# A change to a kernel

A Trainium2 kernel in Tile. Each change is traced through the code before it is run; then its result is given, and at the end why.

## The inputs

From the reference program:

~~~python
D_MODEL = 1024
BATCH = 1
SEQ = 512
DEPTH = 2
CHUNK = 64
N_MIXERS = 2
N_MAMBA = (DEPTH + 1) // 2
N_RWKV = DEPTH // 2
N_VRES = max(N_RWKV - 1, 0)
D_FF = 2816
FFN_HALF = 0.5
NORM_EPS = 1e-6
N_NORMS = 6
M_EXPAND = 2
M_D_INNER = M_EXPAND * D_MODEL
M_HEADDIM = 64
M_HEADS = M_D_INNER // M_HEADDIM
M_GROUPS = 8
M_HPG = M_HEADS // M_GROUPS
M_D_STATE = 128
M_D_CONV = 4
M_CONV_DIM = M_D_INNER + 2 * M_GROUPS * M_D_STATE
M_D_IN_PROJ = M_D_INNER + M_CONV_DIM + M_HEADS
M_DT_MIN = 0.001
M_DT_MAX = 0.1
M_NORM_EPS = 1e-5
R_HEAD = 64
R_HEADS = D_MODEL // R_HEAD
R_DECAY_LORA = 64
R_AAA_LORA = 64
R_MV_LORA = 32
R_GATE_LORA = 128
R_N_SHIFT = 6
R_LNX_EPS = 64e-5
R_L2_EPS = 1e-12
kernel_name = "hybrid_mamba2_rwkv7_macaron_sandwich"
_first_inputs = setup_inputs
_narrow_inputs = setup_inputs
~~~

The reference program's inputs, by name, type and shape:

~~~text
x: float32 [1, 512, 1024]
norms: float32 [2, 6, 1024]
ffn_w_in: float32 [2, 2, 1024, 5632]
ffn_w_out: float32 [2, 2, 2816, 1024]
m_in_proj: float32 [1, 1024, 6176]
m_conv_w: float32 [1, 4, 4096]
m_conv_b: float32 [1, 4096]
m_dt_bias: float32 [1, 32]
m_A_log: float32 [1, 32]
m_D: float32 [1, 32]
m_norm_w: float32 [1, 2048]
m_out_proj: float32 [1, 2048, 1024]
r_mix: float32 [1, 6, 1024]
r_w_rkv: float32 [1, 3, 1024, 1024]
r_w_o: float32 [1, 1024, 1024]
r_w0: float32 [1, 1024]
r_w1: float32 [1, 1024, 64]
r_w2: float32 [1, 64, 1024]
r_a0: float32 [1, 1024]
r_a1: float32 [1, 1024, 64]
r_a2: float32 [1, 64, 1024]
r_v0: float32 [0, 1024]
r_v1: float32 [0, 1024, 32]
r_v2: float32 [0, 32, 1024]
r_g1: float32 [1, 1024, 128]
r_g2: float32 [1, 128, 1024]
r_k_k: float32 [1, 1024]
r_k_a: float32 [1, 1024]
r_r_k: float32 [1, 16, 64]
r_lnx_w: float32 [1, 1024]
r_lnx_b: float32 [1, 1024]
~~~

## The kernel

This version passes the check below. Parts that the changes do not touch are left out, as marked.

~~~python
from contextlib import ExitStack
from itertools import chain
import numpy as np
import concourse.bass as bass
import concourse.bacc as bacc
import concourse.tile as tile
from concourse import mybir
from concourse.bass_utils import run_bass_kernel_spmd
F32 = mybir.dt.float32
F32R = mybir.dt.float32r
I32 = mybir.dt.int32
AF = mybir.ActivationFunctionType
ALU = mybir.AluOpType
ORDERED = {mybir.EngineType.Activation, mybir.EngineType.DVE, mybir.EngineType.Pool}
PSUM = bass.MemoryType.PSUM
DRAM = bass.MemoryType.DRAM
P = 128
T = 512
HT = 256
HALF = (slice(0, 256), slice(256, 512))
SLAB = 1024
D = 1024
KD = D // P
DFF = 2816
KF = DFF // P
EPS = 1e-6
# ... lines 27 to 49 left out
NP = 8
SQ = 8
S0 = "ttxxx"
S1 = "xxt"
SEQ = "s00ezN1x11NN10x110nxN00n0111222tt22NNx02x"
FIRST = "KlGlVltioHHtGGKziiGzK"
UNIT = "aagagahakkgaahtgkazvtaaoza"
UNIT_F = "afkkaghakgafgfhfafgfaavoafzttaaza"
DECAY = float(np.exp(-0.5))
REPS = 64e-5
def step(g, n=1):
# ... lines 61 to 68 stand in the diff
        self.pos = 0
        self.lo_eng = nc.vector
# ... lines 71 to 77 stand in the diff
    def _raw(self, i):
        ap = self.aps[i]
        n = ap.shape[-1]
# ... lines 81 to 107 stand in the diff
            made = i, self._parts(i, *t, self.nc.vector)
            yield
        self._send(*made)
        yield
    def _send(self, i, parts):
        for z, d in zip(parts, self.kept[i]):
            self.nc.sync.dma_start(d, z.bitcast(F32))
    def pause_after(self, n):
# ... lines 116 to 128 stand in the diff
        i = self.pos
        self.pos += 1
        self.prefetch(i)
        return self.parts[i]
class Stage:
    TAIL = 4
    def __init__(self, t, gi, scale):
# ... lines 136 to 152 stand in the diff
    def early(self, hf):
        return iter(())
# ... lines 155 to 164 stand in the diff
        for hf in range(2):
            for k in range(KD):
                self.pre_x(hf, k)
            self.ready(hf)
            for _ in self.head(hf):
                pass
    def add(self, hf, k, z):
        h = self.t.h[k][:, HALF[hf]]
        self.t.tt(h, h, z, ALU.add, self.nc.gpsimd if k % 2 else self.nc.vector)
    def body(self, nxt):
        raise NotImplementedError
class Trunk:
    def __init__(self, ctx, tc, ins, out, plan=("ffn0", "mamba", "ffn1", "ffn2", "rwkv", "ffn3")):
        nc = self.nc = tc.nc
        self.tc, self.ins = tc, ins
        self.const = ctx.enter_context(tc.tile_pool(name="const", bufs=1))
        self.small = ctx.enter_context(tc.tile_pool(name="small", bufs=4))
        self.ps = ctx.enter_context(tc.tile_pool(name="ps", bufs=8, space=PSUM))
# ... lines 183 to 197 stand in the diff
        self.cst = self.const.tile([P, C_END], F32, tag="cst", name="cst")
        nc.scalar.dma_start(self.vec[:, :V_CW], ins["vec"][:, :V_CW])
        for hf in range(2):
            self.stream.load_ahead(hf + 1)
            for k in range(KD):
                nc.sync.dma_start(self.h[k][:, HALF[hf]], x[:, k, HALF[hf]])
        self.stream.load_ahead(4)
        nc.sync.dma_start(self.cst, ins["cst"])
        nc.sync.dma_start(self.vec[:, V_CW:], ins["vec"][:, V_CW:])
        self.ident = self.cst[:, C_ID:C_ID + P]
        self.ones = self.cst[:, C_ONE:C_ONE + P]
        self.tri = self.cst[:, C_TRI:C_TRI + P]
        self.fill = iter(())
        self.new_rs()
        first = stages[0]
        first.start()
        for i, st in enumerate(stages):
            st.body(stages[i + 1] if i + 1 < len(stages) else Output(self, out))
    def slot(self, name, dtype=F32):
        return self.slots.tile([P, T], dtype, tag="s", name=name)
    def bank(self, name):
        return self.ps.tile([P, T], F32, tag="ps", name=name)
    def mm(self, out, lhsT, rhs, start, stop=True):
        self.nc.tensor.matmul(out, lhsT, rhs, start=start, stop=stop, skip_group_check=True)
    def mm3(self, out, w, x, start, stop):
        self.mm(out, w[0], x[0], start, False)
        self.mm(out, w[0], x[1], False, False)
        self.mm(out, w[1], x[0], False, stop)
    def parts(self, t):
        hh, hl = self.slot("hh", F32R), self.slot("hl", F32R)
        self.nc.scalar.copy(hh, t)
        self.nc.vector.tensor_tensor(out=hl, in0=t, in1=hh.bitcast(F32), op=ALU.subtract)
        return hh, hl
    def tt(self, out, a, b, op, eng=None):
        (eng or self.nc.vector).tensor_tensor(out=out, in0=a, in1=b, op=op)
    def stt(self, out, a, s, b, op0, op1):
        self.nc.vector.scalar_tensor_tensor(out=out, in0=a, scalar=s, in1=b, op0=op0, op1=op1)
    def rsqrt(self, y, x):
        for _ in self.rsqrt_steps(y, x):
            step(self.fill)
# ... lines 238 to 244 stand in the diff
        self.tt(t, g, g, ALU.mult)
        self.stt(t, t, -3.562951, x, ALU.mult, ALU.mult)
        self.stt(g, t, 1.50227, g, ALU.add, ALU.mult)
        yield
        self.tt(t, g, g, ALU.mult)
        self.stt(t, t, 64.0 / 9.0, x, ALU.mult, ALU.mult)
        yield
        self.stt(t, t, -10.0 / 3.0, t, ALU.add, ALU.mult)
        self.stt(y, t, 5.0, g, ALU.add, ALU.mult)
        yield
    def new_rs(self):
        self.rs_bank = self.bank("rs_bank")
    def row_sums(self, ssq, nb, acc=None):
        acc = self.rs_bank if acc is None else acc
        for b in range(nb):
# ... lines 260 to 270 stand in the diff
        rb = self.rs_bank[:, HT:] if rb is None else rb
        for b in range(nb):
            self.mm(rb[:, b * P:(b + 1) * P], r[:, b:b + 1].broadcast_to([P, P]), self.ident, start=(b == 0))
        return rb
    def squares(self, hf, step, eng=None):
        res = []
        for k in range(KD):
            s2, h = self.slot("sq")[:, :HT], self.h[k][:, HALF[hf]]
            if k % 2 and not eng:
                self.tt(s2, h, h, ALU.mult)
            else:
                self.nc.scalar.square(s2, h)
            if k % step:
                self.tt(res[-1], res[-1], s2, ALU.add, eng or (self.nc.vector if hf else self.nc.gpsimd))
# ... lines 285 to 291 stand in the diff
        deep = tail == 8 < nk
        whole = wide or not (side or deep)
        place, pairs, banks = {}, {}, []
        def by_tile(ms):
            for m in ms:
                b = self.bank(f"acc{m}")
                banks.append(b)
                for hf in range(2):
                    place[hf, m] = b[:, HALF[hf]]
        def by_half(hf, mps):
            for mp in mps:
                b = pairs[hf, mp] = self.bank(f"acc{hf}{mp}")
                for j in range(2):
                    place[hf, 2 * mp + j] = b[:, HALF[j]]
        if whole:
            by_tile(range(2 * len(mps)))
        else:
            for hf in range(1 if side else 2):
                by_half(hf, mps)
        one_half = bool(side) and not wide
        side = side or iter(())
        def cols(m, k):
            c = (k % 2 * 4 + m % 4 if wide else m) * P
            return slice(c, c + P)
        def mm(hf, m, k, w, x):
            c = cols(m, k)
            self.mm3(place[hf, m], [a[:, c] for a in w], [a[:, HALF[hf]] for a in x],
                     k == 0 and (hf, m // 2) in pairs and m % 2 == 0, k == nk - 1)
        def mm_all(m, k, w, x):
            c = cols(m, k)
            self.mm3(banks[m], [a[:, c] for a in w], x, k == 0, k == nk - 1)
        slab = lambda k: self.stream.get() if k % 2 == 0 or not wide else ws[-1]
        ws, xs = [], []
        order = ExitStack()
        if wide:
            order.enter_context(self.tc.manual_schedule(engines=ORDERED))
        for k in range(nk):
            if deep and k == nk - tail:
                self.stream.pause_after(tail)
            if not deep or k < nk - tail:
                ws.append(slab(k))
            xs.append(get(k))
            if k < nk - tail:
                for m in range(2 * len(mps)):
                    if whole:
                        mm_all(m, k, ws[-1], xs[-1])
                    else:
# ... lines 339 to 344 stand in the diff
                    step(side)
        for _ in side:
            pass
        order.close()
        def products(hf, ms):
            for m in ms:
                for k in range(nk - tail, nk):
                    mm(hf, m, k, ws[k], xs[k])
        def across(hf, mps, ks=range(0 if wide else nk - tail, nk)):
            for k in ks:
                if k == len(ws):
                    ws.append(slab(k))
                for mp in mps:
                    for m in (2 * mp, 2 * mp + 1):
                        mm(hf, m, k, ws[k], xs[k])
        tg, sqs = [[], []], [None, None]
        def square(sq, hf, m):
            nc.scalar.square(sq[:, HALF[m % 2]], place[hf, m])
        def squared(hf, mp, sq=None):
            if sq is None:
# ... lines 365 to 371 left out
            if mp:
                self.tt(sq, sqs[hf], sq, ALU.add, eng)
            if mp == 3:
                self.tt(sq[:, HALF[0]], sq[:, HALF[0]], sq[:, HALF[1]], ALU.add)
# ... lines 376 to 379 left out
        def scale_tile(hf, m):
            if m % 2 == 0:
                tg[hf].append(self.slot("tg"))
            g = self.vec[:, gi * 8 + m:gi * 8 + m + 1]
            nc.vector.tensor_scalar(out=tg[hf][m // 2][:, HALF[m % 2]], in0=place[hf, m], scalar1=g, scalar2=None,
                                    op0=ALU.mult)
        def evac(hf, mp):
            squared(hf, mp)
            scaled(hf, mp)
# ... lines 389 to 395 stand in the diff
                v = tg[hf][mp].rearrange("p (j t) -> p j t", j=2)
                self.tt(v, v, rb.unsqueeze(1).broadcast_to([P, 2, HT]), ALU.mult)
            times(0)
            if last:
                times(1)
            yield
            for mp in range(4):
                for k in (2 * mp, 2 * mp + 1):
                    nxt.add(hf, k, tg[hf][mp][:, HALF[k % 2]])
                if mp < 3 - last:
                    times(mp + 1 + last)
                for k in (2 * mp, 2 * mp + 1):
                    nxt.pre_x(hf, k)
                yield
            yield from nxt.early(hf)
        def run(ops):
            for i in ops:
# ... lines 413 to 416 left out
                elif i in "012":
                    nxt.pair(int(i))
                elif i in "st":
                    self.stream.lo_eng = nc.vector if i == "s" else nc.gpsimd
                    self.stream.parts_ahead(len(self.stream.parts) - self.stream.pos + 1)
                    self.stream.lo_eng = nc.vector
                else:
                    if i == "N":
                        self.fill = xa
                    step({"x": xa, "y": xb, "q": pb}.get(i, nb))
                    self.fill = iter(())
        with self.tc.manual_schedule(engines=ORDERED):
            if wide:
# ... lines 430 to 435 left out
                self.stream.pause_after(nk // 2)
# ... lines 437 to 441 left out
                for i in range(4):
                    across(1, (2,), range(i * nk // 4, (i + 1) * nk // 4))
# ... lines 444 to 447 left out
                self.stream.parts_ahead(4)
                evac(1, 3)
            else:
                if one_half:
                    by_half(1, mps)
                for mp in range(4):
                    if deep and mp % 2 == 0:
                        across(0, (mp, mp + 1))
                    elif tail < min(nk, 8):
# ... lines 457 to 473 left out
                for mp in range(4):
                    if deep:
                        for i in range(2):
                            ks = nk - tail + 4 * i
# ... lines 478 to 483 left out
                        if mp == 2:
                            self.stream.resume()
                            self.stream.hold = True
                            xa, xb, pb, nb = nxt.mixing(0), nxt.mixing(1), nxt.products(), norm(1)
# ... lines 488 to 492 left out
            self.stream.hold = True
            if deep:
                with self.tc.manual_schedule(engines=ORDERED | {mybir.EngineType.PE}):
                    run(SEQ)
                    for i in range((nxt.HEAD + nxt.MORE) // 2):
                        while nxt.done[i] < KD:
                            nxt.pair(i)
                    for _ in chain(xa, nb, xb, pb):
                        pass
            else:
                ha, nb = nxt.head(0), norm(1)
                step(na)
                nxt.ready(0)
                step(ha, 2)
                step(nb)
                step(ha, 2)
                step(nb)
                for _ in range(5):
                    step(ha)
                    step(nb)
                rows = next(iter(nxt.rows), iter(()))
                step(rows)
                self.stream.prefetch(self.stream.pos)
                nxt.ready(1)
                hb = nxt.head(1)
                step(hb, 5)
                step(rows)
                for _ in hb:
                    pass
            if not deep:
                self.stream.hold = False
                self.stream.prefetch()
    def proj(self, outs, x, t0, n, m=P, step=P, first=True, side=None):
        for k in range(KD):
            for o, w, c in outs:
                self.mm3(o, [a[:, c + k * step: c + k * step + m] for a in w], [a[:, t0:t0 + n] for a in x[k]],
                         first and k == 0, k == KD - 1)
            if side and k in (3, 7):
                next(side, None)
class Output(Stage):
    def __init__(self, t, out):
        self.t, self.nc, self.rows = t, t.nc, []
        self.o = out.rearrange("p (k t) -> p k t", k=KD)
    def add(self, hf, k, z):
        self.t.tt(z, z, self.t.h[k][:, HALF[hf]], ALU.add, self.nc.gpsimd if k % 2 else self.nc.vector)
        (self.nc.scalar if hf and k % 2 == 0 else self.nc.sync).dma_start(self.o[:, k, HALF[hf]], z)
    def pre_x(self, hf, k):
        pass
    def ready(self, hf):
        pass
    def head(self, hf):
# ... lines 544 to 552 stand in the diff
            self.hw = [t.stream.get() for _ in range(2 * self.HEAD)]
            self.hb, self.hid = [], {}
        banks = [t.bank("head") for _ in range(self.HEAD)]
        self.hb.append(banks)
        for k in range(KD):
            for j in range(self.HEAD):
                for i in range(2):
                    ms = slice(k * P, (k + 1) * P)
                    t.mm3(banks[j][:, HALF[i]], [a[:, ms] for a in self.hw[2 * j + i]],
                          [a[:, HALF[hf]] for a in self.x[k]], k == 0 and i == 0, k == KD - 1)
            yield
    def start(self):
        t = self.t
        t.stream.hold = True
        self.hb, self.hid, self.hw = [[t.bank("head") for _ in range(self.HEAD)] for _ in HALF], {}, []
        def tile(hf, m):
            for k in range(KD):
                t.mm3(self.hb[hf][m // 2][:, HALF[m % 2]], [a[:, k * P:(k + 1) * P] for a in self.hw[m]],
                      [a[:, HALF[hf]] for a in self.x[k]], k == 0 and m % 2 == 0, k == KD - 1)
        for hf in range(2):
            for k in range(KD):
                self.pre_x(hf, k)
                if hf == 0 and k in (1, 7):
                    self.hw.append(t.stream.get())
            for m in range(2):
                tile(hf, m)
        for m in range(2, 2 * self.HEAD):
            self.hw.append(t.stream.get())
            for hf in range(2):
                tile(hf, m)
        self.ready(0)
        self.ready(1)
        t.stream.hold = False
# ... lines 586 to 600 stand in the diff
                self.gate(j, HALF[hf], HT, [b[:, HALF[0]], b[:, HALF[1]]])
        def between():
            step(self.rows[1])
            yield
            gates(0)
            yield
            yield
            step(self.rows[1])
            gates(1)
# ... lines 610 to 630 stand in the diff
        return [ins["mdt"]] + [ins["min"][j] for j in range(48)] + [ins["mout"][j] for j in range(16)]
    def head(self, hf):
        t = self.t
        if hf == 0:
            self.hw = [t.stream.get() for _ in range(4)]
            self.dtb, self.xb, self.hb = t.bank("dt"), t.bank("x0"), []
        b = t.bank("head")
        self.hb.append(b)
        for k in range(KD):
            x = [a[:, HALF[hf]] for a in self.x[k]]
            t.mm3(self.dtb[:MH, HALF[hf]], [a[:, k * MH:(k + 1) * MH] for a in self.hw[0]], x,
                  k == 0 and hf == 0, k == KD - 1)
            for i in range(2):
                t.mm3(b[:, HALF[i]], [a[:, k * P:(k + 1) * P] for a in self.hw[1 + i]], x,
                      k == 0 and i == 0, k == KD - 1)
            t.mm3(self.xb[:, HALF[hf]], [a[:, k * P:(k + 1) * P] for a in self.hw[3]], x,
                  k == 0 and hf == 0, k == KD - 1)
            yield
    def softplus(self, out, x, n):
        t, nc = self.t, self.nc
        sm = lambda nm: t.small.tile([P, P], F32, tag="sp_" + nm, name=nm, bufs=1)[:, :n]
        e, s, q, p = sm("e"), sm("s"), sm("q"), sm("p")
        t.stt(e, x, -1.0, x, ALU.mult, ALU.max)
        nc.scalar.activation(e, e, AF.Exp, scale=-1.0)
        nc.vector.tensor_scalar(out=s, in0=e, scalar1=2.0, scalar2=None, op0=ALU.add)
# ... lines 656 to 659 left out
        for d in (15, 13, 11, 9, 7, 5, 3):
            t.stt(p, p, 1.0 / d, q, ALU.add, ALU.mult)
        t.stt(p, p, 1.0, s, ALU.add, ALU.mult)
        nc.vector.tensor_scalar(out=e, in0=x, scalar1=0.0, scalar2=None, op0=ALU.max)
        t.stt(out, p, 2.0, e, ALU.mult, ALU.add)
    def body(self, nxt):
        t, nc = self.t, self.nc
        vec, rs = t.vec, self.rs
        sm = lambda nm: t.small.tile([P, P], F32, tag="m_" + nm, name=nm, bufs=1)
        rows_d = t.dram.tile([2, MH, T], F32, tag="mrows", name="mrows")
        yn_d = t.dram.tile([2 * MG, P, T], F32, tag="myn", name="myn")
# ... lines 671 to 673 left out
        def conv(raws):
            a = [t.slot("conv") for _ in raws]
            w = lambda ti, j: vec[:, V_CW + ti * 4 + j: V_CW + ti * 4 + j + 1]
            for z, (raw, ti) in zip(a, raws):
                nc.scalar.activation(z, raw, AF.Identity, scale=w(ti, 3), bias=vec[:, V_CB + ti: V_CB + ti + 1])
            yield
            for z, (raw, ti) in zip(a, raws):
                for s in (1, 2, 3):
                    t.stt(z[:, s:], raw[:, :T - s], w(ti, 3 - s), z[:, s:], ALU.mult, ALU.add)
            yield
            for z in a:
                nc.scalar.activation(z, z, AF.Silu)
            yield a
        def scaled(bank):
            r = t.slot("raw")
            t.tt(r, bank, rs, ALU.mult)
            return r
        def start():
            yield
            step(self.rows[1])
            yield
            nc.scalar.activation(ea[:, :MH], vec[:, V_AL:V_AL + MH], AF.Exp)
            step(self.rows[1])
            dtr = t.slot("dtr")[:MH]
            t.tt(dtr, self.dtb[:MH], rs[:MH], ALU.mult)
            nc.vector.tensor_scalar(out=dtr, in0=dtr, scalar1=vec[:MH, V_DT:V_DT + 1], scalar2=None, op0=ALU.add)
            raw0 = [t.slot("raw") for _ in range(2)]
            for i in range(2):
                for hf in range(2):
                    t.tt(raw0[i][:, HALF[hf]], self.hb[hf][:, HALF[i]], rs[:, HALF[hf]], ALU.mult)
# ... lines 704 to 711 left out
            t.stt(c4(da), c4(dt), -1.0, ea[:, :MH].unsqueeze(1).broadcast_to([P, 4, MH]), ALU.mult, ALU.mult)
# ... lines 713 to 727 left out
            t.tt(ee, pa[:, P:2 * P], acum, ALU.subtract)
            nc.scalar.activation(ee, ee, AF.Exp)
            nc.scalar.activation(eend, pa[:, P:2 * P], AF.Exp)
            load(0)
# ... lines 732 to 736 left out
            xf = next(xc)
            for z in zs:
                nc.scalar.activation(z, z, AF.Silu)
            yield bcf + xf + zs
        rows, erows = {}, {}
        def load(g):
            rows[g], erows[g] = [], []
            for h in range(4 * g, 4 * g + 4):
                for i, lst in ((0, rows), (1, erows)):
                    lst[g].append(t.slot("row"))
                    nc.sync.dma_start(lst[g][-1], rows_d[i, h:h + 1, :].broadcast_to([P, T]))
        def ssd(g, Bf, Cf, x0, x1, z0, z1):
            heads = range(4 * g, 4 * g + 4)
            hs = slice(4 * g, 4 * g + 4)
            rw, er = rows.pop(g), erows.pop(g)
# ... lines 752 to 755 left out
            for c in range(4):
                cs = slice(c * P, (c + 1) * P)
                t.mm(pcb[:, cs], Bf[:, cs], Cf[:, cs], c == 0)
            bt, cb = t.slot("bt"), t.slot("cb")
            nc.scalar.copy(bt, pb)
# ... lines 761 to 763 left out
            for cp in range(2):
                px = t.bank("xT")
                for c in range(2):
                    for q, xf in enumerate((x0, x1)):
                        nc.tensor.transpose(px[:, (2 * c + q) * P:(2 * c + q + 1) * P],
                                            xf[:, (2 * cp + c) * P:(2 * cp + c + 1) * P], t.ident)
# ... lines 770 to 776 left out
            for hl, h in enumerate(heads):
                r = rw[hl]
                for c in range(4):
                    nc.vector.tensor_scalar(out=r[:, c * P:(c + 1) * P], in0=r[:, c * P:(c + 1) * P],
                                            scalar1=acum3[:, c, h:h + 1], scalar2=0.0, op0=ALU.subtract, op1=ALU.min)
                nc.scalar.activation(r, r, AF.Exp)
            for r, e in zip(rw, er):
# ... lines 784 to 787 left out
            for c in range(3):
# ... lines 789 to 791 left out
                if c == 0:
                    nc.scalar.copy(s, pst[:, :256])
                else:
                    v = lambda z: z.rearrange("p (h d) -> p h d", h=4)
                    t.tt(v(s), v(st[-1]), eend3[:, c, hs].unsqueeze(2).broadcast_to([P, 4, 64]), ALU.mult)
                    t.tt(s, s, pst[:, :256], ALU.add)
# ... lines 798 to 800 left out
            for q, (xf, zf) in enumerate(((x0, z0), (x1, z1))):
                py = t.bank("y")
                for c in range(4):
                    for part in range(2):
                        if part and not c:
                            continue
# ... lines 807 to 815 left out
                t.stt(y, xf, vec[:, V_D + 2 * g + q: V_D + 2 * g + q + 1], py, ALU.mult, ALU.add)
                t.tt(y, y, zf, ALU.mult, nc.gpsimd)
                s2 = t.slot("sq")
                nc.scalar.square(s2, y)
                ys.append(y)
                sqs.append(s2)
            if g + 1 < MG:
                load(g + 1)
            t.tt(sqs[0], sqs[0], sqs[1], ALU.add, nc.gpsimd)
# ... lines 825 to 827 left out
            r = t.row_rstd(4, 1.0 / 256, MEPS, ga)
            yield
            rb = t.row_spread(r, 4, t.bank("g_rb"))
            for q in range(2):
                nw = vec[:, V_NW + 2 * g + q: V_NW + 2 * g + q + 1]
                t.stt(ys[q], ys[q], nw, rb, ALU.mult, ALU.mult)
                nc.sync.dma_start(yn_d[2 * g + q], ys[q])
            yield
        def project(side=None):
# ... lines 837 to 840 left out
        def ahead(loads, parts):
# ... lines 842 to 847 left out
        order = ExitStack()
        order.enter_context(t.tc.manual_schedule(engines=ORDERED))
        t.stream.lo_eng = nc.gpsimd
        first = start()
        next(first)
        last = project(first)
        o = project(first)
        for _ in range(2):
            first.send(last)
            last, o = o, project()
# ... lines 858 to 885 left out
        def get(k):
            ahead(k + 5, k + 3)
            return yp[k]
# ... lines 889 to 895 left out
class Rwkv(Stage):
    HEAD = 4
    MORE = 2
    TAIL = 8
    def slabs(self):
# ... lines 901 to 908 left out
    def early(self, hf):
# ... lines 910 to 922 left out
    def mix(self, i, sl, xs, head=False):
        t, nc, prev = self.t, self.nc, None
        a, b = max(sl.start, 1), sl.stop
        def split(k, m, x):
# ... lines 927 to 948 left out
    def mixing(self, hf):
        t = self.t
        sl = HALF[hf]
# ... lines 952 to 974 left out
    def keys(self, hf, k, i=None):
        t, sl = self.t, HALF[hf]
# ... lines 977 to 981 left out
    def body(self, nxt):
        t, nc = self.t, self.nc
        vec = t.vec
# ... lines 985 to 1019 left out
        t.stream.split_ahead = 3
        t.stream.pause_after(27 - len(self.pk))
        def col_sums(acc, j, sq, np=NP):
            n = sq.shape[1]
            t.mm(acc[:2 * np, :n], sel[:, 16 * j:16 * j + 2 * np], sq, j == 0, j == np - 1)
        def zeros():
            rs = t.slot("rh", F32R), t.slot("rl", F32R)
# ... lines 1027 to 1052 left out
        def low_weights():
# ... lines 1054 to 1056 left out
            for z in (self.om, vec[:, V_MIX:V_MIX + 48]):
                m = z.rearrange("p (i k) -> p k i", k=KD)[:, :, 1::3]
                parts = []
# ... lines 1060 to 1076 left out
        order = ExitStack()
        order.enter_context(t.tc.manual_schedule(engines=ORDERED))
        t.stream.hold = True
# ... lines 1080 to 1094 left out
        hid = t.slot("lh")
# ... lines 1096 to 1101 left out
        t.stream.hold = False
        t.stream.prefetch()
        step(ka, 3)
        for _ in mx:
# ... lines 1106 to 1134 left out
        def decay(i):
            sg, al, e, _ = st[i]
# ... lines 1137 to 1140 left out
        def operands(i):
            en, al, e, rows = st.pop(i)
            k = ks.pop(i)
            ar = t.stream.split.tile([P, SLAB], F32, tag="whi", name="ars")
            bk = t.stream.split.tile([P, SLAB], F32, tag="wlo", name="bks")
            kr, m = t.slot("kr"), t.slot("m")
            nc.scalar.activation(m, al, AF.Identity, scale=hka[:, i:i + 1], bias=ka1[:, i:i + 1])
            nc.scalar.activation(al, al, AF.Identity, scale=-0.5, bias=half[:, 0:1])
            t.stt(kr, k, nkk[:, i:i + 1], rows, ALU.mult, ALU.mult)
            t.tt(m, m, k, ALU.mult, nc.gpsimd)
            t.tt(far(bk), qs(m), qs(en), ALU.mult, nc.gpsimd)
            a4, k4, e4 = near(ar), qs(kr), qs(e)
            t.tt(a4[:, :, :, 1:], k4[:, :, :, 1:], e4[:, :, :, :63], ALU.mult)
            nc.scalar.copy(a4[:, :, :, 0:1], k4[:, :, :, 0:1])
            b5 = abd[i % 2].rearrange("p (q s h t) -> p q s h t", q=4, s=2, h=2)
            for h in range(2):
                hp = slice(h * 64, h * 64 + 64)
                nc.scalar.copy(b5[hp, :, :, h, :], a4[hp])
            t.tt(al, al, kr, ALU.mult)
            t.tt(near(bk), qs(al), qs(en), ALU.mult)
            nc.scalar.copy(epc[:, i, :], c8(e)[:, :, 63])
            st[i] = ar, bk, e
# ... lines 1163 to 1174 left out
        def keep(i, pm):
            gs = t.slot("gs")
            nc.scalar.copy(gs, pm)
            nc.sync.dma_start(gd[:, :, i, :], gs.rearrange("p (c t) -> p c t", c=4))
        def invert():
            tm = [t.stream.raw.tile([P, 32, 32], F32, tag="raw", name="tm") for _ in range(2)]
# ... lines 1181 to 1191 left out
            for s in range(1, 31):
                n = 31 - s
                for b in range(2):
                    t3 = tp[:, b, :s * n].rearrange("p (r t) -> p r t", r=s)
# ... lines 1196 to 1207 left out
        def buffers(gq):
            z2 = [t.stream.split.tile([P, SLAB], F32, tag=tag, name="arb") if gq else
                  t.stream.raw.tile([P, SLAB], F32, tag="raw", name="arb") for tag in ("whi", "wlo")]
# ... lines 1211 to 1217 left out
        units = {}
        part = lambda z, il: z[il // 2][:, (il % 2) * 256:(il % 2 + 1) * 256]
        def load(cq, gq):
            un = units[cq, gq] = {"ar": [], "bk": []}
            for j in range(2):
                for nm, src in (("ar", ard), ("bk", bkd)):
                    z = t.slot(nm)
                    nc.sync.dma_start(z.rearrange("p (i x) -> p i x", i=2), src[cq, gq, :, 2 * j:2 * j + 2, :])
                    un[nm].append(z)
            for il in range(4):
                for h in range(2):
                    hp = slice(64 * h, 64 * h + 64)
                    nc.sync.dma_start(arb[gq][il][hp].rearrange("p (c h t) -> p c h t", c=2, h=2)[:, :, h, :],
                                      ard[cq, gq, hp, il, :].rearrange("p (c t) -> p c t", c=2))
# ... lines 1232 to 1242 left out
        def prep(cq, gq):
# ... lines 1244 to 1344 left out
        for n in range(2 * NP):
# ... lines 1346 to 1385 left out
            if n >= 2 * NP - 2:
                if n == 2 * NP - 2:
                    side = prep(0, 0)
                steps("ggvhhkkk" if n % 2 else "gg")
        for _ in inv:
            pass
        gh, y_n = [], []
        def gates():
# ... lines 1394 to 1396 left out
            hid = t.slot("lg")
# ... lines 1398 to 1401 left out
        def places():
            for gq in range(2):
                inverses(0, gq)
                yield
            y_n.extend(zeros() for _ in range(2))
            yield
        second = prep(0, 1)
        side = {**side, **{c.upper(): z for c, z in second.items()}, "l": gates(), "i": places()}
        def advance(cq, gq):
# ... lines 1411 to 1415 left out
            for c2 in range(2):
# ... lines 1417 to 1429 left out
                xs = t.slot("xs")
# ... lines 1431 to 1438 left out
                for il in range(4):
                    cs = slice(il * P, (il + 1) * P)
# ... lines 1441 to 1458 left out
        def finish(hf):
            sl = HALF[hf]
            acc = t.bank("vacc")
# ... lines 1462 to 1469 left out
            ms, r = (t.slot(nm)[:2 * NP, :HT] for nm in ("ms", "rr"))
# ... lines 1471 to 1488 left out
        def split(i, sl):
# ... lines 1490 to 1494 left out
        with t.tc.manual_schedule(engines=ORDERED | {mybir.EngineType.PE}):
            steps(FIRST)
            for j in range(NP - 1):
# ... lines 1498 to 1501 left out
                side = prep(*us[j + 1]) if j else second
                steps(UNIT if j < 4 else UNIT_F, a=advance(*us[j]), f=fin)
        t.stream.resume()
        for _ in fin:
# ... lines 1506 to 1509 left out
        def last():
# ... lines 1511 to 1517 left out
def layouts(inputs):
# ... lines 1519 to 1525 left out
    tiles = w[:, :6144].reshape(KD, P, 48, P).transpose(2, 1, 0, 3)
    order = []
# ... lines 1528 to 1545 left out
    sl = lambda v: v.reshape(KD, P, -1).transpose(1, 0, 2).reshape(P, -1)
# ... lines 1547 to 1552 left out
    one = lambda m: m.astype(np.float32)
    strict, incl, same = one(i < j), one(i <= j), np.kron(np.eye(2), np.ones((64, 64))).astype(np.float32)
# ... lines 1555 to 1565 left out
        np.eye(P, dtype=np.float32), np.ones((P, P), np.float32), np.triu(np.ones((P, P), np.float32)),
    ], axis=1)
    return {k: np.ascontiguousarray(v) for k, v in a.items()}
def kernel(**inputs):
    nc = bacc.Bacc("TRN2", target_bir_lowering=False, num_devices=1)
    arrays = layouts(inputs)
    ins = {k: nc.dram_tensor(f"in_{k}_dram", v.shape, mybir.dt.from_np(v.dtype), kind="ExternalInput").ap()
# ... lines 1573 to 1579 left out
~~~

## The check

Each version is built for the chip and then run in the instruction-level simulator with its race detector on. The run must end, and the outputs must be finite and agree with the reference within bounds. A version can fail by a data race, a semaphore race, a deadlock, NaN or inf, wrong values, a read of memory that it has not written, or a refusal by the build. The simulator fills memory that was never written with NaN and refuses most reads of bytes that still belong to an earlier tile. Tile gives a tile its slot at its first write; tiles of one tag take their slots in the order in which the code first writes them, while other ready work may be reordered; a deadlock over slots is found when the kernel is built.

## Change 1, to the kernel above

~~~diff
--- before.py
+++ after.py
@@ -61,8 +61,8 @@
     for _ in range(n):
         next(g, None)
 class Stream:
-    def __init__(self, nc, raw, split, dram, aps, stored, ahead=6, split_ahead=4):
-        self.nc, self.raw, self.split, self.aps = nc, raw, split, aps
+    def __init__(self, nc, raw, split, dram, aps, stored, own, ahead=6, split_ahead=4):
+        self.nc, self.raw, self.split, self.aps, self.own = nc, raw, split, aps, own
         self.kept = {i: [dram.tile([P, SLAB], F32, tag=f"{z}{i}", name=f"{z}_d") for z in ("khi", "klo")]
                      for i in range(stored[0], stored[0] + stored[1])}
         self.loaded, self.parts = [], []
@@ -71,7 +71,7 @@
         self.ahead, self.split_ahead = ahead, split_ahead
         self.limit = len(aps)
         self.hold = False
-    def _load(self, upto):
+    def load(self, upto):
         while len(self.loaded) < min(upto + 1, self.limit):
             i = len(self.loaded)
             self.loaded.append(None if i in self.kept else self._raw(i))
@@ -81,27 +81,33 @@
         t = self.raw.tile([P, SLAB], F32, tag="raw", name=f"raw{i}")
         self.nc.sync.dma_start(t[:, :n], ap)
         return t, n
-    def _places(self, i):
+    def places(self, i=""):
         return [self.split.tile([P, SLAB], F32R, tag=z, name=f"{z}{i}") for z in ("whi", "wlo")]
     def _parts(self, i, t, n, eng):
-        hi, lo = self._places(i)
+        hi, lo = self.places(i)
         self.nc.scalar.copy(hi[:, :n], t[:, :n])
         eng.tensor_tensor(out=lo[:, :n], in0=t[:, :n], in1=hi[:, :n].bitcast(F32), op=ALU.subtract)
         return hi, lo
     def _split(self, upto):
         while len(self.parts) < min(upto + 1, self.limit):
             i = len(self.parts)
-            self._load(i)
+            if i in self.own:
+                self.parts.append(None)
+                continue
+            self.load(i)
             if i in self.kept:
-                parts = self._places(i)
+                parts = self.places(i)
                 for z, d in zip(parts, self.kept[i]):
                     self.nc.sync.dma_start(z.bitcast(F32), d)
             else:
                 parts = self._parts(i, *self.loaded[i], self.lo_eng)
             self.parts.append(parts)
-    def store(self):
+    def raws(self, i):
+        self.load(i + 1)
+        return [t for t, _ in self.loaded[i:i + 2]]
+    def store(self, first, n):
         made = None
-        for i in self.kept:
+        for i in list(self.kept)[first:first + n]:
             t = self._raw(i)
             if made:
                 self._send(*made)
@@ -116,13 +122,13 @@
         self.limit = self.pos + n
     def resume(self):
         self.limit = len(self.aps)
-        self._load(self.pos + 3)
+        self.load(self.pos + 3)
     def prefetch(self, i=None):
         i = self.pos - 1 if i is None else i
-        self._load(i if self.hold else i + self.ahead)
+        self.load(i if self.hold else i + self.ahead)
         self._split(i if self.hold else i + self.split_ahead)
     def load_ahead(self, n):
-        self._load(self.pos - 1 + n)
+        self.load(self.pos - 1 + n)
     def parts_ahead(self, n):
         self._split(self.pos - 1 + n)
     def get(self):
@@ -136,17 +142,22 @@
         self.t, self.nc, self.gi, self.scale, self.rows = t, t.nc, gi, scale, []
     def slabs(self):
         raise NotImplementedError
+    def own(self):
+        return ()
     def pre_x(self, hf, k):
         t, sl = self.t, HALF[hf]
         if hf == 0:
             if k == 0:
                 self.x, self.sqs, self.rows = [], [], []
                 self.rs = t.slot("rs")
+                self.gamma = self.factors()
             self.x.append((t.slot("xh", F32R), t.slot("xl", F32R)))
-        g = t.vec[:, self.gi * 8 + k: self.gi * 8 + k + 1]
+        g = self.gamma[:, k:k + 1]
         xh, xl = self.x[k]
         self.nc.scalar.mul(xh[:, sl], t.h[k][:, sl], g)
         t.stt(xl[:, sl], t.h[k][:, sl], g, xh[:, sl].bitcast(F32), ALU.mult, ALU.subtract)
+    def factors(self):
+        return self.t.vec[:, self.gi * 8:self.gi * 8 + 8]
     def ready(self, hf):
         self.sqs.append(self.t.squares(hf, SQ, None if hf else self.nc.gpsimd))
         self.rows.append(self.rms_rows(hf))
@@ -155,10 +166,14 @@
     def rms_rows(self, hf):
         t = self.t
         t.row_sums(self.sqs[hf], 2)
-        r = t.row_rstd(2, 1.0 / D, EPS)
+        r = t.row_rstd(2, 1.0 / D, EPS, keep=self.keep(hf))
         yield
-        self.nc.scalar.copy(self.rs[:, HALF[hf]], t.row_spread(r, 2))
+        self.spread(self.rs[:, HALF[hf]], t.row_spread(r, 2))
         yield
+    def keep(self, hf):
+        return None
+    def spread(self, out, rows):
+        self.nc.scalar.copy(out, rows)
     def head(self, hf):
         raise NotImplementedError
     def start(self):
@@ -183,15 +198,18 @@
         self.dram = ctx.enter_context(tc.tile_pool(name="dram", bufs=1, space=DRAM))
         raw = ctx.enter_context(tc.tile_pool(name="raw", bufs=4))
         split = ctx.enter_context(tc.tile_pool(name="split", bufs=8))
-        self.slots = ctx.enter_context(tc.tile_pool(name="slots", bufs=56))
+        self.slots = ctx.enter_context(tc.tile_pool(name="slots", bufs=54))
         make = {"ffn": Ffn, "mam": Mamba, "rwk": Rwkv}
         gis = {"ffn0": 0, "mamba": 2, "ffn1": 4, "ffn2": 6, "rwkv": 8, "ffn3": 10}
         stages = [make[p[:3]](self, gis[p], 0.5 if p[0] == "f" else 1.0) for p in plan]
         slabs = [s.slabs() for s in stages]
-        at = [p[:3] for p in plan].index("rwk")
+        base = [sum(map(len, slabs[:i])) for i in range(len(plan))]
+        own = set()
+        for b, s in zip(base, stages):
+            s.base = b
+            own |= {b + i for i in s.own()}
         self.stream = Stream(nc, raw, split, self.dram, [ap for z in slabs for ap in z],
-                             (sum(map(len, slabs[:at])) + 9, 16))
-        self.store = iter(self.stream.store())
+                             (base[plan.index("rwkv")] + 9, 16), own)
         self.h = [self.slot("h") for _ in range(KD)]
         x = ins["x"].rearrange("p (k t) -> p k t", k=KD)
         self.vec = self.const.tile([P, V_END], F32, tag="vec", name="vec")
@@ -238,7 +256,7 @@
     def rsqrt_steps(self, y, x):
         nc = self.nc
         p, n = x.shape
-        t, g = (self.slot(nm)[:p, :n] if n > 64 else self.small.tile([P, 64], F32, tag=nm, name=nm)[:p, :n]
+        t, g = (self.slot(nm)[:p, :n] if n > 32 else self.small.tile([P, 32], F32, tag=nm, name=nm)[:p, :n]
                 for nm in ("rs_t", "rs_g"))
         nc.vector.tensor_scalar(out=g.bitcast(I32), in0=x.bitcast(I32), scalar1=-0.5, scalar2=float(0x5E8239ED),
                                 op0=ALU.mult, op1=ALU.add)
@@ -260,11 +278,14 @@
             for j, s in enumerate(ssq):
                 self.mm(acc[:, b:b + 1], s[:, b * P:(b + 1) * P], self.ones[:, 0:1],
                         start=(b == 0 and j == 0), stop=(j == len(ssq) - 1))
-    def row_rstd(self, nb, mean, eps, acc=None):
+    def row_rstd(self, nb, mean, eps, acc=None, keep=None):
         acc = self.rs_bank if acc is None else acc
-        ms = self.small.tile([P, 32], F32, tag="ms", name="ms")[:, :nb]
-        self.nc.vector.tensor_scalar(out=ms, in0=acc[:, :nb], scalar1=mean, scalar2=eps, op0=ALU.mult, op1=ALU.add)
-        r = self.small.tile([P, 32], F32, tag="rr", name="rr")[:, :nb]
+        ms = self.small.tile([P, 4], F32, tag="ms", name="ms")[:, :nb] if keep is None else keep
+        if isinstance(eps, float):
+            self.nc.vector.tensor_scalar(out=ms, in0=acc[:, :nb], scalar1=mean, scalar2=eps, op0=ALU.mult, op1=ALU.add)
+        else:
+            self.stt(ms, acc[:, :nb], mean, eps, ALU.mult, ALU.add)
+        r = self.small.tile([P, 4], F32, tag="rr", name="rr")[:, :nb]
         self.rsqrt(r, ms)
         return r
     def row_spread(self, r, nb, rb=None):
@@ -285,7 +306,7 @@
             else:
                 res.append(s2)
         return res
-    def out_phase(self, get, nk, gi, scale, nxt, side=None, wide=False):
+    def out_phase(self, get, nk, gi, scale, nxt, side=None, wide=False, eps=None, more=iter(())):
         nc = self.nc
         mps = range(2) if wide else range(4)
         tail = nk if side and not wide else 0 if wide else nxt.TAIL
@@ -339,6 +360,8 @@
                         for hf in range(2):
                             mm(hf, m, k, ws[-1], xs[-1])
                 step(side)
+                if k % 2:
+                    step(more)
             elif one_half:
                 for m in range(KD):
                     mm(0, m, k, ws[-1], xs[-1])
@@ -389,7 +412,7 @@
         last = isinstance(nxt, Output)
         def norm(hf):
             self.row_sums([sqs[hf]], 2)
-            r = self.row_rstd(2, 1.0 / D / scale ** 2, EPS / scale ** 2)
+            r = self.row_rstd(2, 1.0 / D / scale ** 2, eps[hf] if eps else EPS / scale ** 2)
             yield
             rb = self.row_spread(r, 2)
             def times(mp):
@@ -544,9 +567,25 @@
         return iter(())
 class Ffn(Stage):
     HEAD = 2
+    OWN = 5
+    KEPT = (0, 1, KF - 2, KF - 1)
     def slabs(self):
         f = {0: 0, 4: 1, 6: 2, 10: 3}[self.gi]
         return [self.t.ins["win"][f, j] for j in range(2 * KF)] + [self.t.ins["wout"][f, j] for j in range(KF)]
+    def own(self):
+        return range(2 * self.OWN, 2 * KF)
+    def factors(self):
+        t = self.t
+        g = t.small.tile([P, KD], F32, tag="gamma", name="gamma", bufs=2)
+        self.nc.vector.tensor_scalar(out=g, in0=t.vec[:, self.gi * 8:self.gi * 8 + 8], scalar1=-1.0, scalar2=None,
+                                     op0=ALU.mult)
+        self.eps = []
+        return g
+    def keep(self, hf):
+        self.eps.append(self.t.small.tile([P, 2], F32, tag="eps", name="eps"))
+        return self.eps[hf]
+    def spread(self, out, rows):
+        self.nc.scalar.mul(out, rows, -1.0)
     def head(self, hf):
         t = self.t
         if hf == 0:
@@ -586,15 +625,38 @@
         t.stream.prefetch()
     def gate(self, j, sl, n, gu):
         t = self.t
-        g, u = t.slot("g")[:, :n], t.slot("u")[:, :n]
+        g = t.slot("g")[:, :n]
         if j not in self.hid:
             self.hid[j] = t.slot("hid")
         t.tt(g, gu[0], self.rs[:, sl], ALU.mult)
         self.nc.scalar.activation(g, g, AF.Silu)
-        t.tt(u, gu[1], self.rs[:, sl], ALU.mult)
-        t.tt(self.hid[j][:, sl], g, u, ALU.mult)
+        t.stt(self.hid[j][:, sl], gu[1], -1.0, g, ALU.mult, ALU.mult)
+    def park(self, j):
+        if j not in self.KEPT:
+            self.nc.sync.dma_start(self.hid_d[j], self.hid.pop(j))
+    def fetch(self, j):
+        if j < KF and j not in self.hid:
+            self.hid[j] = self.t.slot("hid")
+            self.nc.sync.dma_start(self.hid[j], self.hid_d[j])
+    def sums(self, k):
+        t, nc = self.t, self.nc
+        f = []
+        for q in (k, k + 4):
+            f.append(t.slot("xf"))
+            nc.scalar.mul(f[-1], t.h[q], self.gamma[:, q:q + 1])
+        (y11, y12), (y21, y22) = ([z[:, sl] for sl in HALF] for z in f)
+        ts = [t.slot("tf") for _ in range(2)]
+        (t1, t2), (t3, t4) = ([z[:, sl] for sl in HALF] for z in ts)
+        t.tt(t1, y11, y12, ALU.subtract)
+        t.tt(t3, y22, y12, ALU.subtract)
+        t.stt(t2, y22, -1.0, t1, ALU.mult, ALU.subtract)
+        t.stt(t4, y21, -1.0, t2, ALU.mult, ALU.subtract)
+        for z in ts:
+            self.tsum.append(t.parts(z))
     def body(self, nxt):
-        t = self.t
+        t, nc = self.t, self.nc
+        self.hid_d = t.dram.tile([KF, P, T], F32, tag=f"hid{self.gi}", name="hid_d")
+        self.tsum, self.w = [], {}
         def gates(hf):
             for j in range(self.HEAD):
                 b = self.hb[hf][j]
@@ -610,21 +672,137 @@
         for _ in self.rows[0]:
             pass
         side = between()
+        prep = None
         order = ExitStack()
-        order.enter_context(t.tc.manual_schedule(engines=ORDERED))
-        for j in range(self.HEAD, KF):
+        order.enter_context(t.tc.manual_schedule(engines=ORDERED | {mybir.EngineType.SP}))
+        t.stream.limit = self.base + 2 * self.OWN + 2
+        for j in range(self.HEAD, self.OWN):
             gu = []
             for i in range(2):
                 gu.append(t.bank("gu"))
                 t.proj([(gu[i], t.stream.get(), 0)], self.x, 0, T, side=side)
-            if j == self.HEAD:
-                order.close()
-            if self.gi == 6:
-                step(t.store)
-            if j == KF - 1:
-                early = [t.parts(self.hid[k]) for k in range(2)]
+            for k in {self.HEAD: (0,), self.HEAD + 1: (1, 2), self.HEAD + 2: (3,)}.get(j, ()):
+                self.sums(k)
+            if j == self.OWN - 1:
+                t.stream.limit = len(t.stream.aps)
+                prep = self.operands(j + 1)
+                step(prep, 3)
             self.gate(j, slice(0, T), T, gu)
-        t.out_phase(lambda k: early[k] if k < 2 else t.parts(self.hid[k]), KF, self.gi + 1, self.scale, nxt)
+            self.park(j)
+        order.close()
+        with t.tc.manual_schedule(engines=ORDERED | {mybir.EngineType.PE, mybir.EngineType.SP}):
+            self.units(prep)
+        t.out_phase(self.get, KF, self.gi + 1, self.scale, nxt, eps=self.eps_out(), more=self.store())
+    def store(self):
+        first, n = {0: (0, 6), 4: (6, 5), 6: (11, 5)}.get(self.gi, (0, 0))
+        return self.t.stream.store(first, n) if n else iter(())
+    def eps_out(self):
+        for e in self.eps:
+            self.nc.vector.tensor_scalar(out=e, in0=e, scalar1=EPS / self.scale ** 2, scalar2=None, op0=ALU.mult)
+        return self.eps
+    def get(self, k):
+        self.fetch(k + 4)
+        return self.first[k] if k < len(self.first) else self.t.parts(self.hid.pop(k))
+    def operands(self, j):
+        t, nc = self.t, self.nc
+        gate, up = t.stream.raws(self.base + 2 * j)
+        a11, a12, a21, a22 = gate[:, :T], gate[:, T:], up[:, :T], up[:, T:]
+        sums = [t.stream.raw.tile([P, SLAB], F32, tag="sums", name="sums", bufs=2) for _ in range(2)]
+        s1, s2, s3, s4 = (z[:, c:c + T] for z in sums for c in (0, T))
+        t.stream.load(self.base + 2 * j + 3)
+        (g_h, g_l), (u_h, u_l), (s_h, s_l), (r_h, r_l) = w = [t.stream.places() for _ in range(4)]
+        self.w[j] = {1: (w[0], 0), 2: (w[0], T), 4: (w[1], 0), 5: (w[2], 0), 6: (w[2], T), 7: (w[3], 0), 3: (w[3], T)}
+        def low(lo, x, hi):
+            t.tt(lo, x, hi.bitcast(F32), ALU.subtract)
+        nc.scalar.copy(g_h, gate)
+        t.tt(s1, a21, a22, ALU.add)
+        t.tt(s2, s1, a11, ALU.add)
+        yield
+        nc.scalar.copy(s_h, sums[0])
+        t.tt(s3, a11, a21, ALU.add)
+        t.tt(s4, a12, s2, ALU.add)
+        yield
+        nc.scalar.copy(u_h[:, :T], a22)
+        low(g_l, gate, g_h)
+        low(u_l[:, :T], a22, u_h[:, :T])
+        yield
+        low(s_l, sums[0], s_h)
+        nc.scalar.copy(r_h, sums[1])
+        low(r_l, sums[1], r_h)
+        yield
+    def units(self, prep):
+        t, nc = self.t, self.nc
+        A, B = HALF
+        xs = {1: [[z[:, A] for z in self.x[k]] for k in range(4)], 2: [[z[:, A] for z in self.x[k + 4]] for k in range(4)],
+              3: [[z[:, B] for z in self.x[k + 4]] for k in range(4)]}
+        for q, o, sl in ((5, 0, A), (6, 0, B), (7, 1, A), (4, 1, B)):
+            xs[q] = [[z[:, sl] for z in self.tsum[2 * k + o]] for k in range(4)]
+        self.x, self.tsum = [], []
+        one, two, side, diff = {}, {}, {}, {}
+        def product(j, q, out, first, last):
+            if j not in self.w:
+                return
+            (hi, lo), c = self.w[j].pop(q)
+            for k in range(4):
+                cs = slice(c + k * P, c + (k + 1) * P)
+                t.mm3(out(j), [hi[:, cs], lo[:, cs]], xs[q][k], first and k == 0, last and k == 3)
+        r1, r2, r5 = lambda j: one[j][:, A], lambda j: two[j][:, A], lambda j: two[j][:, B]
+        inside = lambda j: self.OWN <= j < KF
+        self.first = []
+        for _ in prep:
+            pass
+        for j in range(self.OWN, KF + 2):
+            y, z = j - 1, j - 2
+            if inside(j):
+                one[j], two[j], side[j], diff[j] = t.bank("one"), t.bank("two"), t.slot("side"), t.slot("diff")[:, A]
+                product(j, 1, r1, True, False)
+                nc.scalar.copy(side[j][:, A], r1(j))
+            if inside(y):
+                t.tt(diff[y], diff[y], r1(y), ALU.add)
+            if inside(j):
+                product(j, 5, r5, True, False)
+                nc.scalar.copy(diff[j], r5(j))
+            if inside(z):
+                g = side[z]
+                t.tt(g, two[z], g, ALU.add)
+                t.tt(g, g, self.rs, ALU.mult)
+            nxt = self.operands(j + 1) if inside(j + 1) else self.out_parts(j)
+            step(nxt)
+            if inside(y):
+                product(y, 4, r1, False, True)
+            if inside(z):
+                nc.scalar.activation(g, g, AF.Silu)
+            step(nxt)
+            if inside(j):
+                product(j, 6, r1, False, False)
+                product(j, 2, r2, False, True)
+                nc.scalar.copy(side[j][:, B], r1(j))
+            step(nxt)
+            if inside(z):
+                hid = self.hid[z] = t.slot("hid")
+                t.tt(hid[:, A], g[:, A], r1(z), ALU.mult)
+                t.tt(hid[:, B], g[:, B], diff[z], ALU.mult)
+                self.park(z)
+                for d in (one, two, side, diff):
+                    del d[z]
+            if inside(y):
+                product(y, 3, r5, False, True)
+            step(nxt)
+            if inside(j):
+                product(j, 7, r1, False, False)
+    def out_parts(self, j):
+        t, n = self.t, 2 * (j - KF + 1)
+        t.stream.pos = self.base + 2 * KF
+        if j > KF:
+            return
+        for i in range(2):
+            self.fetch(2 + n + i)
+            t.stream.load_ahead(n + i + 2)
+            t.stream.parts_ahead(n + i + 1)
+            yield
+            if j == KF:
+                self.first.append(t.parts(self.hid.pop(i)))
+            yield
 class Mamba(Stage):
     def slabs(self):
         ins = self.t.ins
~~~

### Trace

**Step 1. The diff in order.**
- `Stream`: new `own`; `_load`→`load`, `_places`→`places`; `_split` appends `None` for owned slabs; `raws`; `store(first, n)`.
- `Stage`: `gamma` from `factors()`, hooks `keep` and `spread`.
- `Trunk`: slots 56→54, `base` per stage, `own` set; no more global store.
- `rsqrt_steps`/`row_rstd`: smaller small tiles, tensor `eps`, `keep`.
- `out_phase`: `eps`, `more`, a step of `more` at odd k.
- `Ffn`: negated gamma and rs, `gate` without rs on the up half, `park`/`fetch` through `hid_d`, `sums`, `operands`, `units`, `out_parts`; new tag `sums` (2 × 4 KiB).

**Step 2. Signs of the first five blocks.** Is the double negation consistent? `gamma` is multiplied by -1.0, so a projection holds −gate·x. `spread` writes −rs, so `t.tt(g, gu[0], self.rs[:, sl], ALU.mult)` gives +gate·x·rs. The up bank holds −up·x and `t.stt(self.hid[j][:, sl], gu[1], -1.0, g, ...)` restores it. The hidden value is now too large by 1/rs per token. The output norm removes a per-token factor if its epsilon is multiplied by 1/rs². `keep` makes `ms` = mean+EPS = 1/rs², and `eps_out` multiplies it by EPS/scale²; `row_rstd` then does `self.stt(ms, acc[:, :nb], mean, eps, ...)`, one PSUM input and one SBUF input, [P,2] each. Exact.

**Step 3. The seven-product algebra.** Put A11=−a11, A12=−a12, A21=a21, A22=a22, B=y (negated x). The code's s1=S1, s2=S2, s3=−S3, s4=−S4; t1=−T1, t2=−T2, t3=T3, t4=T4. Products: p1=−P1, p2=−P2, p3=−P3, p4=P4, p5=−P5, p6=−P6, p7=−P7. Then C11=−(p1+p2), C12=−(p1+p6+p5+p3), C21=−(p1+p6+p7+p4), C22=−(p1+p6+p7+p5), where C1=gate·x and C2=−up·x. So the gate sums need the negative rs, which they get, and the up sums need no sign, which they have. The map `self.w[j]` pairs 4 with u_h (a22), 3 with column T of w[3] (s4); `xs` takes `tsum[2*k+o]` with (5,0,A), (6,0,B), (7,1,A), (4,1,B), i.e. t1, t2, t3, t4. All match.

**Step 4. Do the accumulators hold those sums when read?** Trip j: p1 starts `one` (start true), `side` A copies p1. p5 starts `two` half B, `diff` copies p5. p6 adds to r1; p2 goes to half A of `two` with start false. Half A's bits were cleared by p5's start, since the Trainium skill's PSUM page says first_mm clears the whole 2 KiB bank on the written quadrants; p2 therefore overwrites, then accumulates. `side` B copies p1+p6; p7 is added. Trip j+1: `t.tt(diff[y], diff[y], r1(y), ALU.add)` precedes `product(y, 4, r1, False, True)`, so diff=p5+p1+p6+p7. p3 joins half B after the copy of p5. Trip j+2: `two+side` gives p1+p2 and p5+p3+p1+p6. Right, and no group's bits are cleared midway: each bank gets one start.

**Step 5. Banks.** Trips j, y, z hold 2 each, 6 of 8. `gu` of j=4 is read by `gate` before the units; one and two of z are read before trip z+3 asks for new ones. No shortage.

**Step 6. Weight buffers, 8 each of whi and wlo.** Trip j: block j holds 4, block y still holds w[1] and w[3]. `operands(j+1)` writes g_h, then s_h: two free. u_h comes in its third segment, after `product(y, 4…)` was emitted; r_h in the fourth, after `product(y, 3…)`. For wlo: g_l, u_l in the third, s_l, r_l in the fourth. Each wait points to earlier PE work, and that PE work waits only on earlier ACT and DVE reads and writes. The four `step(nxt)` calls run all four segments, so block j+1 is whole before trip j+1. The first block gets `step(prep, 3)` and `for _ in prep`.

**Step 7. Raw slabs.** `limit = base+12` lets slabs 10 and 11 load; `_split` puts `None` for them. `operands(5)` loads 12, 13; `operands(j)` loads up to 2j+3, needing two slots freed by block j−1, whose readers were all emitted. `operands(21)` loads 44, 45, the first two output slabs. `out_parts(21)` sets `pos = base+44`; `parts_ahead(1)` appends the remaining `None`s to 43, then splits 44. Trip 22 splits 46 and 47. Indices agree. The two `sums` tiles are read by the fourth segment before the next block writes them.

**Step 8. Slots, 54.** Mid units: h 8, x 16, rs 1, tsum 16, side/diff 6, hid 0 and 1: 49, plus hid[z] 50 and one store in flight 51. Trip 21 adds fetched hid 2 and 3: 52, or 53 with hid[18]'s store in flight. That store sits earlier on the SP queue, so even a wait ends. Trip 22 has no block j and drops half of x and tsum. It fits. Slot peaks of Mamba and Rwkv cannot be counted; their lines are left out.

**Step 9. Hidden tiles through DRAM.** KEPT is 0, 1, 20, 21; the others are written by `park`. `fetch(2)`, `fetch(3)` in trip 21, 4 and 5 in trip 22, then `fetch(k + 4)`. Could one be fetched before its store? hid[19] is stored in trip 21 and fetched at k=15; `hid_d` is a tracked tile. `first` gets two entries at j=22, used by k=0 and 1; 20 and 21 are found in `hid`. Every read has its writer.

**Step 10. Store.** Six items need 7 steps, five need 6. ffn0 and ffn1 with tail 4: odd k below 18, 9 steps. ffn2 with tail 8: odd k below 14, 7 steps. All 16 are sent before Rwkv slabs are read; the prefetch at k≤13 stays short of them. Split slots: 5 live plus two of the store, 7 of 8.

**Step 11. Small things.** `keep(hf)` appends in order, as rows[0] finishes before rows[1] starts. eps needs at most 4, gamma 2. rs half B is written in the second projection's k=7 step, before `gate(2)`. `sums` runs for k 0; 1, 2; 3 at j=2, 3, 4, before h changes. Space: +8 KiB for `sums`, −4 KiB slots, about −1.6 KiB small tiles, about +2.4 KiB net; the total cannot be formed since V_END and C_END are left out.

**Step 12. Weighing.** No fault is found. Left open are the SBUF total and the slot peak of the hidden stages at 54. The riskiest new access is p2 into half A of `two` without a start; it is closed by `product(j, 5, r5, True, False)` earlier in the same PE order. The forecast is a pass.

Verdict before the run: it passes the check (chance of passing: 82 in 100).

### Result

The version passed the check. It also gave the right result on a Trainium2 chip.

## Why change 1 passed

A near version deadlocked:

~~~text
DeadlockException: Deadlock detected!
Tile sums_790 (needed by I-803, InstTensorTensor from kernel.py::250) is waiting for a slot of tag 'raw' of pool 'raw' (bufs=5); all of that tag's slots are held by raw10_622, raw11_649, raw12_718, raw13_745, sums_789.
If the tiles on a line above must be live at the same time, raise bufs= for their tag or give some of them another tag.
  line 1754, in kernel: with tile.TileContext(nc) as tc, ExitStack() as ctx:
~~~

From that version to this one (the hunks that bear on the fault; 3 others are left out):

~~~diff
--- before.py
+++ after.py
@@ -197,7 +197,7 @@
         self.ps = ctx.enter_context(tc.tile_pool(name="ps", bufs=8, space=PSUM))
         self.dram = ctx.enter_context(tc.tile_pool(name="dram", bufs=1, space=DRAM))
-        raw = ctx.enter_context(tc.tile_pool(name="raw", bufs=5))
+        raw = ctx.enter_context(tc.tile_pool(name="raw", bufs=4))
         split = ctx.enter_context(tc.tile_pool(name="split", bufs=8))
-        self.slots = ctx.enter_context(tc.tile_pool(name="slots", bufs=56))
+        self.slots = ctx.enter_context(tc.tile_pool(name="slots", bufs=54))
         make = {"ffn": Ffn, "mam": Mamba, "rwk": Rwkv}
         gis = {"ffn0": 0, "mamba": 2, "ffn1": 4, "ffn2": 6, "rwkv": 8, "ffn3": 10}
@@ -675,7 +675,6 @@
         prep = None
         order = ExitStack()
-        order.enter_context(t.tc.manual_schedule(engines=ORDERED))
-        ahead = t.stream.ahead
-        t.stream.ahead = 4
+        order.enter_context(t.tc.manual_schedule(engines=ORDERED | {mybir.EngineType.SP}))
+        t.stream.limit = self.base + 2 * self.OWN + 2
         for j in range(self.HEAD, self.OWN):
             gu = []
@@ -709,5 +708,5 @@
         gate, up = t.stream.raws(self.base + 2 * j)
         a11, a12, a21, a22 = gate[:, :T], gate[:, T:], up[:, :T], up[:, T:]
-        sums = [t.stream.raw.tile([P, SLAB], F32, tag="raw", name="sums") for _ in range(2)]
+        sums = [t.stream.raw.tile([P, SLAB], F32, tag="sums", name="sums", bufs=2) for _ in range(2)]
         s1, s2, s3, s4 = (z[:, c:c + T] for z in sums for c in (0, T))
         t.stream.load(self.base + 2 * j + 3)
~~~

The weak place is the slots for the first seven-product block. `operands(5)` has `raw10` to `raw13` loaded, and the two `sums` tiles must be live beside them: six tiles.

In the near version all six share tag `raw` with `bufs=5`. `ahead = 4` lets the get of slab 9 load up to `raw13`, so four slots are gone, and `sums_789` takes the fifth. `sums_790` is first written by a tensor add, likely `t.tt(s3, a11, a21, ALU.add)`. `raw10` and `raw11` are read later on the ordered DVE, by `low(g_l, gate, g_h)` and `low(u_l[:, :T], a22, u_h[:, :T])`. `raw12` and `raw13` serve the next block, and `sums_789` is still read by `low(s_l, sums[0], s_h)`. No slot can come free, as the message says.

Here `tag="sums", name="sums", bufs=2` gives the sums their own slots, so the four of `raw` hold exactly slabs 10 to 13. `t.stream.limit = self.base + 2 * self.OWN + 2` stops the prefetch at slab 11 until `operands` asks for 12 and 13; default `ahead=6` would have asked for 14 and 15 as well (effect not run). The rule comes from the message and the code's order.

The trace in hindsight. The forecast was right. Step 7 decided it: slabs 10 and 11 before the block, 12 and 13 inside it, and both `sums` tiles read in the fourth segment before the next block writes them. With step 1's separate tag, that closes the cycle, though it does not spell out that sharing `raw` would deadlock. Recounted: 49 slots mid units and 53 at the peak of trip 21, six banks, 9 and 7 steps of `more`. The pass settles the doubts of steps 8, 11 and 12 left to unseen lines: the SBUF total and the hidden stages' slot peak at 54.

To carry over. When new temporaries are built from prefetched tiles, count those tiles, the prefetch and the temporaries together against their tag's `bufs`, and check whether the reads that free a slot come later on the same ordered engine than the write that needs one.
